# A change to a kernel

A Trainium2 kernel in Tile. Each change is traced through the code before it is run; then its result is given, and at the end why.

## The inputs

From the reference program:

~~~python
D_MODEL = 1024
BATCH = 1
SEQ = 256
DEPTH = 1
PLE_DIM = 256
EPS = 1e-6
GLA_HEADS = 4
GLA_DK = 64
GLA_DV = 128
GLA_LOWRANK = 16
GLA_TAU = 16.0
GLA_CHUNK = 64
DIFF_HEADS = 4
DIFF_DH = 64
DIFF_DV = 2 * DIFF_DH
ROPE_THETA = 500000.0
ROPE_DIM = DIFF_DH // 4
Q_BLOCK = 128
N_GROUPS = 4
EXPERTS_PER_GROUP = 8
N_EXPERTS = N_GROUPS * EXPERTS_PER_GROUP
TOP_K = 2
D_EXPERT = 256
SPLIT_SIZES = (
    GLA_HEADS * GLA_DK,
    GLA_HEADS * GLA_DK,
    GLA_HEADS * GLA_DV,
    GLA_HEADS * GLA_DV,
    GLA_LOWRANK,
    DIFF_HEADS * 2 * DIFF_DH,
    DIFF_HEADS * 2 * DIFF_DH,
    DIFF_HEADS * DIFF_DV,
    D_MODEL,
    D_MODEL,
)
D_IN = sum(SPLIT_SIZES)
kernel_name = "hybrid_gla_diffattn_hmoe_block"
~~~

The reference program's inputs, by name, type and shape:

~~~text
x: float32 [1, 256, 1024]
p: float32 [1, 1, 256, 256]
positions: int32 [1, 256]
attn_norm: float32 [1, 1024]
w_in: float32 [1, 1024, 5136]
w_a2: float32 [1, 16, 256]
b_a: float32 [1, 256]
gla_norm: float32 [1, 128]
lambda_q1: float32 [1, 64]
lambda_k1: float32 [1, 64]
lambda_q2: float32 [1, 64]
lambda_k2: float32 [1, 64]
diff_subln: float32 [1, 128]
w_branch_a: float32 [1, 512, 1024]
w_branch_b: float32 [1, 512, 1024]
w_out: float32 [1, 1024, 1024]
ffn_norm: float32 [1, 1024]
w_router_group: float32 [1, 1024, 4]
b_router_group: float32 [1, 4]
w_router_expert: float32 [1, 1024, 32]
b_router_expert: float32 [1, 32]
w_gate: float32 [1, 32, 1024, 256]
w_up: float32 [1, 32, 1024, 256]
w_down: float32 [1, 32, 256, 1024]
w_ple: float32 [1, 256, 1024]
ple_norm: float32 [1, 1024]
w_ple_gate: float32 [1, 1024, 1024]
final_norm: float32 [1024]
~~~

## The kernel

This version passes the check below. Parts that the changes do not touch are left out, as marked.

~~~python
from contextlib import ExitStack
import numpy as np
import concourse.bass as bass
import concourse.tile as tile
from concourse import mybir
from concourse.masks import make_identity
from concourse._compat import with_exitstack
F32 = mybir.dt.float32
F32R = mybir.dt.float32r
BF16 = mybir.dt.bfloat16
I32 = mybir.dt.int32
U32 = mybir.dt.uint32
AF = mybir.ActivationFunctionType
ALU = mybir.AluOpType
AX = mybir.AxisListType
PSUM = bass.MemoryType.PSUM
P = 128
T = 256
NT = T // P
D = 1024
KC = D // P
EPS = 1e-6
LAMBDA_INIT = 0.2
NEG = -3.0e38
NE = 32
CAP = 32
NQ = NE // 4
FE = 256
NSLOT = 22
NFREE = NSLOT - 12
ROWS = 8
EVERY = 3
W1, W2 = 4, 3
SG = 54
LG0, LG1, LG2 = 1, 1, 1
LATE = 2
WARM = 1, 2, 2, 2
LAG = 7
DUM1, DUM2, DUM3 = 5, 3, 0
C_GQK, C_GV, C_GR, C_AL = 0, 512, 1024, 1536
C_DQ, C_DK, C_DV, C_GA, C_GB = 1552, 2064, 2576, 3088, 4112
class Ordered:
    def __init__(self, tc, engine):
        self.tc, self.engine, self.on = tc, engine, True
    def __getattr__(self, name):
        def call(*args, **kwargs):
            ins = getattr(self.engine, name)(*args, **kwargs)
            return self.tc.keep_in_program_order(ins) if self.on else ins
        return call
@with_exitstack
# ... lines 51 to 56 left out
):
# ... lines 58 to 61 left out
    cst = ctx.enter_context(tc.tile_pool(name="cst", bufs=1))
    slots = ctx.enter_context(tc.tile_pool(name="slots", bufs=1))
    psa = ctx.enter_context(tc.tile_pool(name="psa", bufs=4, space=PSUM))
    psb = ctx.enter_context(tc.tile_pool(name="psb", bufs=4, space=PSUM))
    stage, ext = ExitStack(), []
    wst = stage.enter_context(tc.tile_pool(name="wst", bufs=3))
    def slot(k, shape, dtype, name):
        return (ext[0] if k == NSLOT else slots).tile([P] + shape, dtype, tag=f"S{k}", name=name)
    def by_rows(a):
        return a.rearrange("q (p r) -> q p r", r=ROWS)
    def by_runs(t, n):
        return xh[:, t, :].rearrange("q (r p) -> q p r", r=ROWS)[:, n * 64:(n + 1) * 64, :]
    def acc_bank(name):
        return psa.tile([P, 512], F32, tag="pa", name=name)
    def bank(name):
        return psb.tile([P, 512], F32, tag="pb", name=name)
    V, A, E, Y, Q = (Ordered(tc, e) for e in (nc.vector, nc.scalar, nc.tensor, nc.sync, nc.gpsimd))
    def col(t, a):
        return a[:, t:t + 1]
    xh = cst.tile([P, NT, D], F32, name="xh")
    xn = slot(NSLOT - 1, [NT, D], F32, "xn")
    tmp = slot(9, [2048], F32, "tmp")
    early = slot(6, [2048], F32, "early")
    xsq, g_attn, invf = early[:, 0:D], early[:, 1024:1032], early[:, 1032:1040]
    ang, rnd, tmpa = [early[:, 1080 + 16 * i:1096 + 16 * i].rearrange("p (t j) -> p t j", t=NT) for i in range(3)]
    posT, lsum = early[:, 1072:1074], early[:, 1074:1076]
    av, vecs = tmp[0:KC, 1664:1792], tmp[0:10, 1536:1664]
    posi, posf = tmp[0:NT, 1280:1408].bitcast(I32), tmp[0:NT, 1408:1536]
    wa2, alT = tmp[:, 1024:1280], tmp[:, 1792:2048]
    babc = tmp[:, 0:256]
    lams = tmp[:, 256:512].rearrange("p (i n) -> p i n", i=4)
    rts = tmp[:, 512:1024].rearrange("p (i h n) -> p i h n", i=4, h=16)
    def load_x(t, n):
        Y.dma_start(xn[:, t, n * 512:(n + 1) * 512], xs[t * P:(t + 1) * P, n * 512:(n + 1) * 512])
    load_x(0, 0)
    Y.dma_start(av, attn_norm[0].rearrange("(k p) -> k p", p=P))
    load_x(1, 0)
    Q.dma_start(posi, positions[0].rearrange("(t p) -> t p", p=P))
    wr = cst.tile([P, KC, 40], F32, name="wr")
    brt = cst.tile([P, 40], F32, name="brt")
    warm = cst.tile([P, 1], F32, name="warm")
    V.memset(warm, 0.0)
    A.activation(warm, warm, AF.Sin)
    V.memset(early[:, 0:512], 1.0)
    pw = bank("warm")
    for _ in range(2):
        E.matmul(pw[:, 0:432], early[:, 0:P], early[:, 0:432], start=True, stop=True)
    ident = cst.tile([P, P], F32, name="ident")
    make_identity(nc, ident)
    halfpi = cst.tile([P, 1], F32, name="halfpi")
    Q.memset(halfpi, float(np.float32(np.pi / 2)))
    for j in range(8):
        Q.memset(invf[:, j:j + 1], float(np.float32(500000.0 ** (-j / 8.0))))
    msk = slot(10, [4, P], F32, "msk")
    tri, tru, gmask = msk[:, 0, :], msk[:, 1, :], msk[:, 2:4, :]
    Q.memset(tri, 1.0 / 16.0)
    Q.affine_select(tri, tri, pattern=[[1, P]], compare_op=ALU.is_ge, fill=0.0, base=0, channel_multiplier=-1)
    Q.memset(tri[0:64, 64:128], 0.0)
    Q.memset(tru, 1.0 / 16.0)
    Q.affine_select(tru, tru, pattern=[[-1, P]], compare_op=ALU.is_gt, fill=0.0, base=0, channel_multiplier=1)
    Q.memset(tru[64:128, 0:64], 0.0)
    ind = cst.tile([P, 2], F32, name="ind")
    Q.memset(ind, 0.0)
    Q.memset(ind[0:64, 0:1], 1.0 / 16.0)
    Q.memset(ind[64:128, 1:2], 1.0 / 16.0)
    Q.memset(gmask, 1.0)
    Q.affine_select(gmask, gmask, pattern=[[0, 2], [1, P]], compare_op=ALU.is_ge, fill=0.0, base=0, channel_multiplier=-1)
    Q.memset(gmask[0:64, :, 64:128], 0.0)
    cmask = cst.tile([P, P], F32, name="cmask")
    Q.memset(cmask, 0.0)
    Q.affine_select(cmask, cmask, pattern=[[-1, P]], compare_op=ALU.is_ge, fill=NEG, base=0, channel_multiplier=1)
# ... lines 133 to 135 left out
    iota = cst.tile([P, NE], F32, name="iota")
    Q.iota(iota, pattern=[[1, NE]], base=0, channel_multiplier=0, allow_small_or_imprecise_dtypes=True)
    def rsqrt_steps(y, ss, scale):
        n = y.shape[-1]
        v = cst.tile([P, 8], F32, tag="rs_v", name="rs_v", bufs=2)[:, 0:n]
        a = cst.tile([P, 8], F32, tag="rs_a", name="rs_a", bufs=2)[:, 0:n]
# ... lines 142 to 146 left out
        for _ in range(3):
            yield 1
            if n == 1:
                V.scalar_tensor_tensor(a, y, v, y, ALU.mult, ALU.mult)
            else:
                V.tensor_tensor(a, y, y, ALU.mult)
                V.tensor_tensor(a, a, v, ALU.mult)
            V.scalar_tensor_tensor(y, a, 1.5, y, ALU.add, ALU.mult)
    def rsqrt(ss, n, scale, name):
        y = cst.tile([P, n], F32, tag=f"rs_{name}", name=f"{name}_y")
        for _ in rsqrt_steps(y, ss, scale):
            pass
        return y
    ring = list(range(11, NSLOT - 2)) + [NSLOT - 1, 2, 5, 3, 6, 8, 7, 4, 9, 10, NSLOT - 2, 1, 0, NSLOT]
    ring2 = ring[:15] + ring[19:-1]
    tiles = []
# ... lines 163 to 168 left out
    def slot_of(i):
        return ring[i] if i < len(ring) else ring2[(i - len(ring)) % len(ring2)]
    halves = []
    def refill(n=1, whole=True):
        for _ in range(n):
            i = next(order, None)
            if i is None:
                break
            wt = slot(slot_of(i), [4, 512], F32, f"wt{i}")
            flat = wt.rearrange("p a b -> p (a b)").rearrange("p (k n) -> p k n", k=2)
            kind, q, j = tiles[i]
            if kind == "gu":
                dst = wt.rearrange("p a b -> p (a b)").rearrange("p (r f) -> p r f", r=ROWS)
                wtiles[tiles[i]] = dst
                src = (w_gate, w_up)[j // 4][4 * q + j % 4].rearrange("(p r) f -> p r f", r=ROWS)
                halves.extend([(dst, src)] if whole else [(dst[:, r:r + 4], src[:, r:r + 4]) for r in (0, 4)])
            elif kind == "dq":
                dst = wt.rearrange("p a b -> p (a b)").rearrange("p (e n) -> p e n", e=8)
                wtiles[tiles[i]] = dst
                src = w_down[4 * q:4 * q + 4, :, j * 256:(j + 1) * 256].rearrange("e (k p) n -> p (e k) n", p=P)
                halves.extend((dst[:, 4 * e:4 * e + 4, :], src[:, 4 * e:4 * e + 4, :]) for e in range(2))
            else:
                wtiles[tiles[i]] = flat
                src = w_down[4 * q + j].rearrange("(p k) n -> p k n", p=P) if kind == "d" else \
                    w_ple_gate[j * 256:(j + 1) * 256, :].rearrange("(k p) n -> p k n", p=P)
                halves.extend([(flat, src)] if whole and kind == "d" else [(flat[:, k, :], src[:, k, :]) for k in range(2)])
        while whole and halves:
            Y.dma_start(*halves.pop(0))
    def split(hi, lo, src, gain):
        if gain is None:
            return (A.activation(hi, src, AF.Copy),
                    V.tensor_tensor(lo, src, hi.bitcast(F32), ALU.subtract))
        return (A.activation(hi, src, AF.Copy, scale=gain),
                V.scalar_tensor_tensor(lo, src, gain, hi.bitcast(F32), ALU.mult, ALU.subtract))
    xT = [slot(i, [KC, T], F32R, f"xT{i}") for i in range(2)]
    sinT = cst.tile([P, NT, 8], F32, name="sinT")
    cosT = cst.tile([P, NT, 8], F32, name="cosT")
    def wait(n):
        for _ in range(n):
            yield 1
    def small_loads():
        yield from wait(6)
        for dst, src in ((g_exp, ffn_norm[0].rearrange("(p r) -> p r", r=ROWS)), (babc, b_a.to_broadcast([P, 256])), (vecs[0:8, :], ffn_norm[0].rearrange("(k p) -> k p", p=P)), (vecs[8:9, :], gla_norm), (vecs[9:10, :], diff_subln),
                         *((lams[:, j, :], l.to_broadcast([P, 64])) for j, l in enumerate((lambda_q1, lambda_k1, lambda_q2, lambda_k2)))):
            yield 1
            Y.dma_start(dst, src)
    def rope_steps():
        yield from wait(W1)
        V.tensor_copy(posf, posi)
        yield 1
        pp = bank("pp")
        E.transpose(pp[:, 0:2], posf, ident[0:NT, 0:NT])
        V.tensor_copy(posT, pp[:, 0:2])
        for t in range(NT):
            Q.tensor_scalar(ang[:, t, :], invf, posT[:, t:t + 1], None, ALU.mult)
        MAGIC = 12582912.0
        Q.tensor_scalar(rnd, ang, float(np.float32(1.0 / (2 * np.pi))), MAGIC, ALU.mult, ALU.add)
        Q.tensor_scalar(rnd, rnd, MAGIC, None, ALU.subtract)
        c1 = 201.0 / 32.0
        c2 = 253.0 / 131072.0
        c3 = float(np.float32(2 * np.pi - c1 - c2))
        for c in (c1, c2, c3):
            Q.tensor_scalar(tmpa, rnd, -c, None, ALU.mult)
            Q.tensor_tensor(ang, ang, tmpa, ALU.add)
        Q.tensor_scalar(ang, ang, 3.1415925, -3.1415925, ALU.min, ALU.max)
        yield from wait(W2)
        A.activation(sinT, ang, AF.Sin)
        A.activation(ang, ang, AF.Abs)
        A.activation(cosT, ang, AF.Sin, scale=-1.0, bias=halfpi)
        yield 1
    pv = bank("pv")
    E.transpose(pv[:, 0:8], av, ident[0:8, 0:8])
    V.tensor_copy(g_attn, pv[:, 0:8])
    xps = {}
    def x_transposed(q):
        for t in range(NT):
            xps[q, t] = bank(f"pxT{t}{q}")
            for j in range(4):
                E.transpose(xps[q, t][:, j * P:(j + 1) * P], xn[:, t, (4 * q + j) * P:(4 * q + j + 1) * P], ident)
    def x_parts(k, ts=range(NT)):
        q, j = k // 4, k % 4
        if (q, 0) not in xps:
            x_transposed(q)
        for t in ts:
            split(xT[0][:, k, t * P:(t + 1) * P], xT[1][:, k, t * P:(t + 1) * P], xps[q, t][:, j * P:(j + 1) * P], g_attn[:, k:k + 1])
    scr = cst.tile([P, P], BF16, name="scr")
    ssx = cst.tile([P, NT], F32, name="ssx")
    rstd = []
    ready = []
    def until(what):
        while what not in ready:
            yield 1
    def x_norm():
        yield from wait(4)
        for t in range(NT):
            yield 1
            A.activation(xsq, xn[:, t, :], AF.Square, accum_out=ssx[:, t:t + 1])
        rstd.append(cst.tile([P, NT], F32, name="rstd"))
        yield 1
        yield from rsqrt_steps(rstd[0], ssx, 1.0 / D)
        yield 1
        A.activation(gqk[0], gqk_acc[0], AF.Copy, scale=col(0, rstd[0]))
        V.tensor_scalar(gqk[1], gqk_acc[1], col(1, rstd[0]), None, ALU.mult)
        ready.append("rstd")
    units, raws, parts, fill = [], {}, {}, list(range(NFREE))
    back, side = lanes = [[], []]
    more = slot(NSLOT - 2, [4, 512], F32, "more_r")
    def raw_load(i):
        if i < len(units) and i not in raws and i not in parts and i >= state["i"]:
            src, kc, n, name = units[i][0]
            raws[i] = wst.tile([P, kc, n], F32, tag="w_raw", name=f"{name}_r", bufs=4) if (i + 2) // 4 % 2 else \
                more[:, (i + 2) % 4, :].rearrange("p (k n) -> p k n", k=kc)
            Y.dma_start(raws[i], src.rearrange("(k p) n -> p k n", p=P))
    def part(i):
        if i < len(units) and i not in parts:
            src, kc, n, name = units[i][0]
            if i == 0:
                x_parts(0, [0])
            elif i < KC:
                x_parts(i)
            if units[i][3]:
                tag, bufs = ("w_raw",) * 2 if i == state.get("last") else ("w_h", "w_l"), 4 if i == state.get("last") else None
                parts[i] = [wst.tile([P, kc, n], F32R, tag=tag[c], name=f"{name}_{'hl'[c]}", bufs=bufs) for c in range(2)]
                split(parts[i][0], parts[i][1], raws.pop(i), None)
            else:
                parts[i] = raws.pop(i)
            if i == 0:
                x_parts(0, [1])
    def step(n=1, lane=0):
        for _ in range(n):
            gens = lanes[lane]
            while gens:
                try:
                    waits[lane] = next(gens[0]) or 2
                    break
                except StopIteration:
                    gens.pop(0)
    def both(*gens):
        gens = list(gens)
        while gens:
            for g in list(gens):
                try:
                    next(g)
                except StopIteration:
                    gens.remove(g)
            yield 1
    def run(upto):
        while state["i"] < upto:
            i = state["i"]
            for a in range(8):
                raw_load(i + a)
                if a < 3:
                    part(i + a)
            units[i][1](parts.pop(i))
            state["i"] = i + 1
            part(i + 3)
            raw_load(i + 8)
            if units[i][2]:
                units[i][2]()
            for lane in range(2):
                waits[lane] -= 1
                if waits[lane] <= 0:
                    waits[lane] = 2
                    step(lane=lane)
            if KC <= i < state.get("quiet", i + 1) and i % EVERY == EVERY - 1:
                if fill and not halves:
                    fill.pop()
                    refill(whole=False)
                if halves:
                    Y.dma_start(*halves.pop(0))
    state = {"i": 0}
    waits = [2, 2]
    def mm3(acc, a, b, first, last):
        E.matmul(acc, a[0], b[0], start=first, stop=False)
        E.matmul(acc, a[1], b[0], start=False, stop=False)
        E.matmul(acc, a[0], b[1], start=False, stop=last)
    def stream(aT, nk, w, c0, name, done, mk=acc_bank):
        acc = []
        def emit(k):
            def f(ws):
                if k == 0:
                    acc.extend(mk(f"{name}_{t}") for t in range(NT))
                for t in range(NT):
                    mm3(acc[t], [a[:, k, t * P:(t + 1) * P] for a in aT], [w_[:, 0, :] for w_ in ws], k == 0, k == nk - 1)
            return f
        for k in range(nk):
            units.append(((w[k * P:(k + 1) * P, c0:c0 + 512], 1, 512, f"{name}_{k}"), emit(k),
                          (lambda: done(acc)) if k == nk - 1 else None, True))
    def proj(c0, dst, name, then=None):
        def done(acc):
            for t in range(NT):
                A.activation(dst[t], acc[t], AF.Copy, scale=col(t, rstd[0]))
            if then is not None:
                back.append(then())
        stream(xT, KC, w_in, c0, name, done)
    gq = slot(2, [4, 512], F32, "gq")
    gqk, gv = [gq[:, t, :] for t in range(NT)], [gq[:, 2 + t, :] for t in range(NT)]
    glc = slot(5, [2048], F32, "glc")
    xl = glc[:, 0:512].rearrange("p (t n) -> p t n", t=NT)
    la = glc[:, 512:1024].rearrange("p (t n) -> p t n", t=NT)
    eb = glc[:, 1024:1792].rearrange("p (i n) -> p i n", i=3)
    ke = glc[:, 1792:2048]
    gqk_acc = []
    stream(xT, KC, w_in, C_GQK, "gqk", gqk_acc.extend)
    for i in range(2):
        raw_load(i)
    for t in range(NT):
        load_x(t, 1)
    def x_copied():
        for n in range(2):
            for t in range(NT):
                yield 2
                cs = slice(n * 512, (n + 1) * 512)
                A.activation(by_runs(t, n), by_rows(xn[:, t, cs]), AF.Copy)
    gains = cst.tile([P, 10], F32, name="gains")
    g_ffn, g_gla = gains[:, 0:8], gains[:, 8:9]
    g_exp = cst.tile([P, KC], F32, name="g_exp")
    g_diff = cst.tile([P, 1], F32, name="g_diff")
    nlam = cst.tile([P, 1], F32, name="nlam")
    def small_steps():
        pv = bank("pv2")
        E.transpose(pv[:, 0:10], vecs, ident[0:10, 0:10])
        V.tensor_copy(gains, pv[:, 0:10])
        V.tensor_scalar(g_diff, gains[:, 9:10], 1.0 - LAMBDA_INIT, None, ALU.mult)
        V.tensor_tensor(lams[:, 0::2, :], lams[:, 0::2, :], lams[:, 1::2, :], ALU.mult)
        V.tensor_reduce(lsum, lams[:, 0::2, :], AX.X, ALU.add)
        yield 1
        A.activation(lsum, lsum, AF.Exp)
        V.tensor_tensor(nlam, lsum[:, 1:2], lsum[:, 0:1], ALU.subtract)
        V.tensor_scalar(nlam, nlam, LAMBDA_INIT, None, ALU.subtract)
        yield 1
# ... lines 400 to 402 left out
    def forget(k0):
        def f(ws):
            if k0 == 0:
                pal.append(bank("pal"))
            for c in range(2):
                for k in range(4):
                    E.matmul(pal[0][32 * k:32 * k + 32, 0:T], ws[:, k, 0:32], xT[c][:, k0 + k, :].bitcast(F32),
                             start=k0 == c == 0, stop=k0 > 0 and c == 1)
            if k0:
                V.tensor_copy(alT, pal[0][:, 0:T])
        return f
    def log_gate():
        yield from until("rstd")
        for t in range(NT):
            pl = bank(f"pl{t}")
            E.matmul(pl[:, 0:256], alT[:, t * P:(t + 1) * P], wa2, start=True, stop=True)
            V.scalar_tensor_tensor(xl[:, t, :], pl[:, 0:256], col(t, rstd[0]), babc, ALU.mult, ALU.add)
        V.scalar_tensor_tensor(la, xl, -1.0, xl, ALU.mult, ALU.max)
        A.add_instruction(mybir.InstLoadActFuncSet(name=nc.get_next_instruction_name(), act_func_set_id=6))
        yield LG0
        A.activation(la, la, AF.Exp, scale=-1.0)
        yield LG1
        A.activation(la, la, AF.Ln, bias=1.0)
        yield LG2
        V.scalar_tensor_tensor(la, xl, 0.0, la, ALU.min, ALU.subtract)
        ready.append("la")
    for k0 in range(0, KC, 4):
        units.append(((w_in[k0 * P:(k0 + 4) * P, C_AL:C_AL + P], 4, P, f"w_al{k0}"), forget(k0),
                      (lambda: side.extend([log_gate(), x_copied()])) if k0 else None, False))
    gla = slot(3, [2048], F32, "gla")
    sts = gla[:, 0:1536].rearrange("p (i h j v) -> p i h j v", i=3, h=2, j=2)
    qd = gla[:, 1536:2048].rearrange("p (i n) -> p i n", i=2)
    glb = slot(4, [4, 4, P], F32, "glb")
    osl = slot(6, [4, 4, P], F32, "osl")
    oa, ob = [osl[:, t] for t in range(NT)], [osl[:, 2 + t] for t in range(NT)]
    decT = cst.tile([P, 2, 2 * NT], F32, name="decT")
    states = [None]
    Q.memset(gla[:, 0:1536], 0.0)
    Q.memset(glb[:, 0:2], 0.0)
    attT, qdT = [glb[:, t] for t in range(NT)], []
    ssa = cst.tile([P, NT, 4], F32, name="ssa")
    def gla_steps():
        yield from until("la")
        for t in range(NT):
            pb = bank(f"pb{t}")
            E.matmul(pb[:, 0:256], tri, la[:, t, :], start=True, stop=True)
            E.matmul(pb[:, 256:512], tru, la[:, t, :], start=True, stop=True)
            pd = bank(f"pd{t}")
            for hp in range(2):
                E.matmul(pd[:, 2 * hp:2 * hp + 2], la[:, t, hp * P:(hp + 1) * P], ind, start=True, stop=True)
            A.activation(decT[:, :, 2 * t:2 * t + 2], pd[:, 0:4].rearrange("p (h c) -> p h c", h=2), AF.Exp)
            A.activation(eb[:, 0, :], pb[:, 0:256], AF.Exp)
            A.activation(eb[:, 1, :], pb[:, 0:256], AF.Exp, scale=-1.0)
            A.activation(eb[:, 2, :], pb[:, 256:512], AF.Exp)
            V.scalar_tensor_tensor(qd[:, 0, :], gqk[t][:, 0:256], 0.125, eb[:, 0, :], ALU.mult, ALU.mult)
            V.tensor_tensor(qd[:, 1, :], gqk[t][:, 256:512], eb[:, 1, :], ALU.mult)
            Q.tensor_tensor(ke, gqk[t][:, 256:512], eb[:, 2, :], ALU.mult)
            yield
            pq = bank(f"pq{t}")
            for i in range(2):
                for hp in range(2):
                    E.transpose(pq[:, (2 * i + hp) * P:(2 * i + hp + 1) * P], qd[:, i, hp * P:(hp + 1) * P], ident)
            qkT = glb[:, 2 + t].rearrange("p (a b) c -> p a b c", a=2)
            V.tensor_copy(glb[:, 2 + t], pq.rearrange("p (a c) -> p a c", a=4))
            qdT.append(qkT)
            yield
            pas = [bank(f"pa{t}{j}") for j in range(2)]
            for hp in range(2):
                for j in range(2):
                    r = slice(64 * j, 64 * j + 64)
                    E.matmul(pas[j][:, hp * P:(hp + 1) * P], qkT[r, 1, hp, :], qkT[r, 0, hp, :], start=True, stop=True)
            for j in range(2):
                V.copy_predicated(attT[t][:, j::2, :], gmask.bitcast(I32), pas[j][:, 0:256].rearrange("p (h c) -> p h c", h=2))
            yield 1
            for c in range(2 if t < NT - 1 else 1):
                rc = slice(64 * c, 64 * c + 64)
                pu = bank(f"pu{t}{c}")
                for h in range(4):
                    E.matmul(pu[64 * (h % 2):64 * (h % 2) + 64, (h // 2) * P:(h // 2 + 1) * P],
                                     ke[rc, h * 64:(h + 1) * 64], gv[t][rc, h * P:(h + 1) * P], start=True, stop=True)
                st = sts[:, 2 * t + c]
                for j in range(2):
                    r = slice(64 * j, 64 * j + 64)
                    for hp in range(2):
                        src = pu[r, hp * P:(hp + 1) * P]
                        if states[-1] is None:
                            V.tensor_copy(st[r, hp, j, :], src)
                        else:
                            V.scalar_tensor_tensor(st[r, hp, j, :], states[-1][r, hp, j, :],
                                                           decT[r, hp, 2 * t + c:2 * t + c + 1], src, ALU.mult, ALU.add)
                states.append(st)
            yield
        for t in range(NT):
            po = bank(f"po{t}")
            cs = [c for c in range(2) if states[2 * t + c] is not None]
            def intra(h, c=None):
                r = slice(0, P) if c is None else slice(64 * c, 64 * c + 64)
                E.matmul(po[r, h * P:(h + 1) * P], attT[t][:, h, r], gv[t][:, h * P:(h + 1) * P], start=h == 0,
                                 stop=h == 3 and c not in cs)
            for h in range(3):
                intra(h)
            for c in range(2):
                intra(3, c)
            for c in cs:
                for hp in range(2):
                    E.matmul(po[64 * c:64 * c + 64, hp * 256:(hp + 1) * 256], qdT[t][:, 0, hp, 64 * c:64 * c + 64],
                                     states[2 * t + c][:, hp].rearrange("p j v -> p (j v)"), start=False, stop=hp == 1)
            for h in range(4):
                A.activation(scr, po[:, h * P:(h + 1) * P], AF.Square, accum_out=ssa[:, t, h:h + 1])
            V.tensor_copy(oa[t].rearrange("p h v -> p (h v)"), po)
            yield 1
        fill.append(0)
    proj(C_GV, gv, "gv", gla_steps)
    dqk_s = slot(7, [NT, 2, 8, 64], F32, "dqk")
    dqk = [dqk_s[:, t] for t in range(NT)]
    dvs = slot(8, [4, 512], F32, "dvs")
    dv, sr = [dvs[:, t] for t in range(NT)], [dvs[:, 2 + t] for t in range(NT)]
    ssb = cst.tile([P, NT, 4], F32, name="ssb")
    def rotate():
        for t in range(NT):
            x1 = dqk[t].rearrange("p a h d -> p (a h) d")[:, :, 0:8]
            x2 = dqk[t].rearrange("p a h d -> p (a h) d")[:, :, 8:16]
            cb = cosT[:, t, :].unsqueeze(1).to_broadcast([P, 16, 8])
            sbc = sinT[:, t, :].unsqueeze(1).to_broadcast([P, 16, 8])
            rt = [rts[:, i] for i in range(4)]
            Q.tensor_tensor(rt[0], x1, cb, ALU.mult)
            Q.tensor_tensor(rt[1], x2, sbc, ALU.mult)
            Q.tensor_tensor(rt[2], x2, cb, ALU.mult)
            Q.tensor_tensor(rt[3], x1, sbc, ALU.mult)
            Q.tensor_tensor(x1, rt[0], rt[1], ALU.subtract)
            Q.tensor_tensor(x2, rt[2], rt[3], ALU.add)
        return diff_steps()
    def diff_steps():
        dTs = slot(3, [2, NT, 4, P], F32, "dTs")
        yield 1
        for t in range(NT):
            for i in range(2):
                pt = bank(f"pdT{t}{i}")
                for h in range(4):
                    E.transpose(pt[:, h * P:(h + 1) * P], dqk[t][:, i, 2 * h:2 * h + 2, :].rearrange("p c d -> p (c d)"), ident)
                V.tensor_copy(dTs[:, i, t], pt.rearrange("p (h t) -> p h t", h=4))
                yield 1
# ... lines 545 to 547 left out
        mx = cst.tile([P, NT, 8], F32, name="mx")
        sm = cst.tile([P, NT, 8], F32, name="sm")
        def scores(t):
# ... lines 551 to 553 left out
            for g in range(ng // 2):
                pps = [bank(f"psc{t}{g}{c}") for c in range(2)]
                for j in range(per):
                    h = g * per + j
                    for c in range(2):
                        r = slice(64 * c, 64 * c + 64)
                        E.matmul(pps[c][:, j * nk * P:(j + 1) * nk * P], dTs[r, 0, t, h, :], dTs[r, 1, 0:nk, h, :], start=True, stop=True)
                for c in range(2):
                    pv3 = pps[c].rearrange("p (j k) -> p j k", j=per)
                    hs = slice(4 * c + g * per, 4 * c + (g + 1) * per)
                    sl = s[:, hs, :]
                    if nk > 1:
                        A.activation(sl[:, :, 0:(nk - 1) * P], pv3[:, :, 0:(nk - 1) * P], AF.Copy)
                    V.tensor_tensor(sl[:, :, (nk - 1) * P:], pv3[:, :, (nk - 1) * P:], cmask.unsqueeze(1).to_broadcast([P, per, P]), ALU.add)
                    V.tensor_reduce(mx[:, t, hs], sl, AX.X, ALU.max)
                    V.tensor_scalar(mx[:, t, hs], mx[:, t, hs], -0.125, None, ALU.mult)
                    yield 1
        def exps(t):
            for hc in range(8):
                A.activation(ss[t][:, hc, :], ss[t][:, hc, :], AF.Exp, scale=0.125, bias=mx[:, t, hc:hc + 1], accum_out=sm[:, t, hc:hc + 1])
                if hc % 2:
                    yield 1
        def weights(t):
            s = ss[t]
            V.reciprocal(sm[:, t], sm[:, t])
            V.tensor_scalar(sm[:, t, 4:8], sm[:, t, 4:8], nlam, None, ALU.mult)
            for h in range(4):
                V.tensor_scalar(s[:, 4 + h, :], s[:, 4 + h, :], sm[:, t, 4 + h:5 + h], None, ALU.mult)
                V.scalar_tensor_tensor(s[:, h, :], s[:, h, :], sm[:, t, h:h + 1], s[:, 4 + h, :], ALU.mult, ALU.add)
                yield 1
        def outputs(t):
            nk, s, wT = t + 1, ss[t], wTs[t]
            for kt in range(nk):
                pt = bank(f"pwT{t}{kt}")
                for h in range(4):
                    E.transpose(pt[:, h * P:(h + 1) * P], s[:, h, kt * P:(kt + 1) * P], ident)
                V.tensor_copy(wT[:, kt], pt.rearrange("p (h t) -> p h t", h=4))
                yield 1
            yield 1
            po = bank(f"pob{t}")
            for h in range(4):
                for kt in range(nk):
                    E.matmul(po[:, h * P:(h + 1) * P], wT[:, kt, h, :], dv[kt][:, h * P:(h + 1) * P],
                             start=kt == 0, stop=kt == nk - 1)
            V.tensor_copy(ob[t].rearrange("p h v -> p (h v)"), po)
            for h in range(4):
                A.activation(scr, po[:, h * P:(h + 1) * P], AF.Square, accum_out=ssb[:, t, h:h + 1])
                if h == 1:
                    yield 1
# ... lines 603 to 616 left out
    def gate_r(acc):
        for t in range(NT):
            A.activation(sr[t], acc[t], AF.Copy, scale=col(t, rstd[0]))
        back.append(head_steps(1))
    def gate_r_steps():
        sgr.append(slot(7, [NT, 512], F32, "sgr"))
        for t in range(NT):
            yield 1
            A.activation(sgr[0][:, t, :], sr[t], AF.Sigmoid)
    def gate_ab(b, n):
        def done(acc):
            if b == n == 0:
                side.append(gate_r_steps())
                side.append(head_steps(0))
            for t in range(NT):
                A.activation(sg[t][:, b, n * 512:(n + 1) * 512], acc[t], AF.Sigmoid, scale=col(t, rstd[0]))
        return done
    oTs, sgr = {}, []
    def head_steps(b):
        o, ss = ((oa, ssa), (ob, ssb))[b]
        r = cst.tile([P, 4 * NT], F32, name=f"ro{b}")
        yield from rsqrt_steps(r, ss.rearrange("p t h -> p (t h)"), 1.0 / P)
        for t in range(NT):
            (Q, V)[b].tensor_tensor(o[t], o[t], r[:, 4 * t:4 * t + 4].unsqueeze(2).to_broadcast([P, 4, P]), ALU.mult)
            if b == 0:
                Q.tensor_tensor(o[t], o[t], sr[t].rearrange("p (h v) -> p h v", h=4), ALU.mult)
# ... lines 643 to 647 left out
        for t in range(NT):
            pt = bank(f"poT{t}{b}")
            for h in range(4):
                E.transpose(pt[:, h * P:(h + 1) * P], o[t][:, h, :], ident)
            sl = [oT[:, i, :, t * P:(t + 1) * P] for i in range(2)]
            split(sl[0], sl[1], pt.rearrange("p (h t) -> p h t", h=4), (g_gla, g_diff)[b])
            yield 2
    stream(xT, KC, w_in, C_GR, "gr", gate_r)
    for n in range(2):
        for b in range(2):
            stream(xT, KC, w_in, (C_GA, C_GB)[b] + n * 512, f"sg{b}{n}", gate_ab(b, n))
    run(SG)
    A.activation(warm, warm, AF.Sigmoid)
    run(len(units) - 12)
    Q.memset(wr[:, :, 4:8], 0.0)
    Q.memset(brt[:, 4:8], NEG)
    Y.dma_start(wr[:, :, 0:4], w_router_group[0].rearrange("(p r) g -> p r g", r=ROWS))
    Y.dma_start(wr[:, :, 8:40], w_router_expert[0].rearrange("(p r) g -> p r g", r=ROWS))
    Q.tensor_tensor(wr, wr, g_exp.unsqueeze(2).to_broadcast([P, KC, 40]), ALU.mult)
    Y.dma_start(brt[:, 0:4], b_router_group.to_broadcast([P, 4]))
    Y.dma_start(brt[:, 8:40], b_router_expert.to_broadcast([P, NE]))
    run(len(units) - 4)
    for lane in (1, 0):
# ... lines 671 to 674 left out
    def branch(b, n):
        def done(acc):
            for t in range(NT):
                sl = sg[t][:, b, n * 512:(n + 1) * 512]
                V.tensor_tensor(sl, acc[t], sl, ALU.mult)
            if b == 1:
                back.append(merge_steps(n))
        return done
    def merge_steps(n):
        if n == 0:
            mT.extend(slot(i, [KC, T], F32R, f"mT{i}") for i in range(2))
        for t in range(NT):
            sl = sg[t][:, 0, n * 512:(n + 1) * 512]
            V.tensor_tensor(sl, sl, sg[t][:, 1, n * 512:(n + 1) * 512], ALU.add)
        yield 5 - n
        for t in range(NT):
            pt = bank(f"pmT{t}{n}")
            for j in range(4):
                k = 4 * n + j
                E.transpose(pt[:, j * P:(j + 1) * P], sg[t][:, 0, k * P:(k + 1) * P], ident)
            sl = [mT[i][:, 4 * n:4 * n + 4, t * P:(t + 1) * P] for i in range(2)]
            split(sl[0], sl[1], pt.rearrange("p (k t) -> p k t", k=4), None)
# ... lines 697 to 705 left out
    def inv_root(y, ms):
        V.scalar_tensor_tensor(y, ms[0], EPS, ms[1], ALU.add, ALU.add)
        Q.tensor_tensor(y, y, mhalf, ALU.pow)
    def norm2(t):
        inv_root(col(t, rstd2), (ss2[:, t, 0:1], ss2[:, t, 1:2]))
    ss2 = cst.tile([P, NT, 2], F32, name="ss2")
    ph1, h1T = {}, {}
    def h1_half(t, n):
        cs = slice(n * 512, (n + 1) * 512)
        V.tensor_tensor(by_runs(t, n), by_rows(accw[t][n]), by_runs(t, n), ALU.add)
    def h1_turn(t, n, copy=None):
        ph1[t, n] = bank(f"ph1T{t}{n}")
        for j in range(4):
            k = 4 * n + j
            E.transpose(ph1[t, n][:, j * P:(j + 1) * P], xh[:, t, k * P:(k + 1) * P], ident)
        h1T[t, n] = wst.tile([P, 1, 512], F32, tag="w_raw", name=f"h1T{t}{n}", bufs=4)
        if (t, n) == (1, 1):
            V.tensor_copy(h1T[t, n][:, 0, :], ph1[t, n])
        else:
            A.activation(h1T[t, n][:, 0, :], ph1[t, n], AF.Copy)
    def h1_square(t, n):
        A.activation(accw[t][n], xh[:, t, n * 512:(n + 1) * 512], AF.Square, scale=1.0 / 32, accum_out=ss2[:, t, n:n + 1])
    def out_mm(t, n, k, ws):
        mm3(accw[t][n], [a[:, k, t * P:(t + 1) * P] for a in mT], [w_[:, 0, :] for w_ in ws], k == 0, k == KC - 1)
    def out_unit(k, n):
        def f(ws):
            if k == 0 and n == 0:
                accw.extend([acc_bank(f"wo{m}_{t}") for m in range(2)] for t in range(NT))
            if 2 * k + n < 2 * KC - 3:
                for t in range(NT):
                    out_mm(t, n, k, ws)
# ... lines 737 to 755 left out
        return f
    for k in range(KC):
        for n in range(2):
            units.append(((w_out[k * P:(k + 1) * P, n * 512:(n + 1) * 512], 1, 512, f"wo{n}_{k}"), out_unit(k, n),
                          (lambda: fill.extend(range(2))) if (k, n) == (1, 1) else None, True))
    state["last"] = len(units) - 1
    state["quiet"] = len(units) - 8
# ... lines 763 to 768 left out
    def logits(t, n):
        for j in range(4):
            k = 4 * n + j
            E.matmul(prs[t][:, 0:40], h1T[t, n][:, 0, j * P:(j + 1) * P], wr[:, k, :], start=k == 0, stop=k == KC - 1)
    logits(0, 0)
    h1_turn(1, 0)
# ... lines 775 to 783 left out
    ext.append(ctx.enter_context(tc.tile_pool(name="ext", bufs=1, reuse_waits="tile")))
    refill()
    Y.on = False
    wk = ctx.enter_context(tc.tile_pool(name="wk", bufs=1, reuse_waits="tile"))
    misc = wk.tile([P, D], F32, name="misc")
# ... lines 789 to 791 left out
    def xg_tile(name):
        return wk.tile([P, KC, P], F32, tag="xg", name=name)
    def ys_tile(q):
        if q < 2:
            return wk.tile([P, D], F32, tag="xg", name=f"ys{q}")
        if not late_s:
            late_s.append(slot(NSLOT, [4, 512], F32, "late"))
        return late_s[0][:, 0:2, :].rearrange("p a b -> p (a b)")
    onesb = wk.tile([P, P], BF16, name="onesb")
    Q.memset(onesb, 1.0)
    trib = scr
    Q.affine_select(trib, onesb, pattern=[[1, P]], compare_op=ALU.is_ge, fill=0.0, base=0, channel_multiplier=-1)
    def transposed(dst, t, name):
        for q in range(2):
            pt = bank(f"{name}{t}{q}")
            for j in range(4):
                k = 4 * q + j
                E.transpose(pt[:, j * P:(j + 1) * P], xh[:, t, k * P:(k + 1) * P], ident)
            V.tensor_tensor(dst[:, 4 * q:4 * q + 4, :], pt.rearrange("p (k t) -> p k t", k=4),
                                    g_exp[:, 4 * q:4 * q + 4].unsqueeze(2).to_broadcast([P, 4, P]), ALU.mult)
    lg = wk.tile([P, NT, 40], F32, name="lg")
    Mb = wk.tile([P, NT, NE], BF16, name="Mb")
    comb = wrf[:, 0:64].rearrange("p (t e) -> p t e", t=NT)
    rk = wk.tile([P, NT, NE], F32, name="rk")
    def sm(shape, name, dt=F32):
        return wk.tile([P] + shape, dt, name=f"r_{name}")
# ... lines 818 to 822 left out
    def one_hot(q, t):
        if q not in dfs:
            dfs[q] = wk.tile([P, NT, 4, CAP], BF16, tag="df", name=f"df{q}")
            pqs[q] = wk.tile([P, NT, 4 * CAP], F32, tag="pq", name=f"pq{q}")
        df = dfs[q][:, t]
        yield V.tensor_tensor(df, rk[:, t, 4 * q:4 * q + 4].unsqueeze(2).to_broadcast([P, 4, CAP]),
                              iota[:, 0:CAP].unsqueeze(1).to_broadcast([P, 4, CAP]), ALU.subtract)
        yield V.tensor_scalar(pqs[q][:, t, :], df.rearrange("p e s -> p (e s)"), 1.0, col(t, rstd2), ALU.is_equal, ALU.mult)
    def gather(q, t):
        if q not in pgs:
            pgs[q] = [bank(f"pxg{q}{kk}") for kk in range(2)]
        for kk in range(2):
            for j in range(4):
                k = 4 * kk + j
                E.matmul(pgs[q][kk][:, j * P:(j + 1) * P], xh[:, t, k * P:(k + 1) * P], pqs[q][:, t, :],
                         start=t == 0 and j == 0, stop=t == NT - 1 and j == 3)
                yield 1
    def route(t):
        yield V.scalar_tensor_tensor(lg[:, t, :], prs[t][:, 0:40], col(t, rstd2), brt, ALU.mult, ALU.add)
        yield V.max(g8[:, t, :], lg[:, t, 0:8])
        yield V.max_index(gi8[:, t, :], g8[:, t, :], lg[:, t, 0:8])
        yield V.tensor_tensor(pen[:, t, :], iota[:, 0:4], gi8[:, t, 0:1].to_broadcast([P, 4]), ALU.not_equal)
        yield V.scalar_tensor_tensor(em[:, t, :].rearrange("p (g j) -> p g j", g=4), pen[:, t, :].unsqueeze(2).to_broadcast([P, 4, 8]),
                                     NEG, lg[:, t, 8:40].rearrange("p (g j) -> p g j", g=4), ALU.mult, ALU.add)
        yield V.max(e8[:, t, :], em[:, t, :])
        yield V.max_index(ei8[:, t, :], e8[:, t, :], em[:, t, :])
        yield V.tensor_tensor(oh[:, t], iota.unsqueeze(1).to_broadcast([P, 2, NE]), ei8[:, t, 0:2].unsqueeze(2).to_broadcast([P, 2, NE]),
                              ALU.is_equal)
        yield V.tensor_tensor(Mb[:, t, :], oh[:, t, 0, :], oh[:, t, 1, :], ALU.add)
        sl = pk[:, t * NE:(t + 1) * NE]
        for u in range(t):
            E.matmul(sl, onesb, Mb[:, u, :], start=u == 0, stop=False)
        E.matmul(sl, trib, Mb[:, t, :], start=t == 0, stop=True)
        ready.append(f"pk{t}")
        keep_warm((DUM2, DUM3)[t])
        yield V.tensor_tensor(rk[:, t, :], sl, Mb[:, t, :], ALU.mult)
        yield from one_hot(0, t)
        for i, _ in enumerate(gather(0, t)):
            if i > 2:
                yield from until("pk1")
    def keep_warm(n):
        idle = bank("idle") if n else None
        for _ in range(n):
            E.matmul(idle[:, 0:P], ident, ident, start=True, stop=True)
    keep_warm(DUM1)
    routes = [route(t) for t in range(NT)]
    for _ in range(LAG):
        next(routes[0])
    while routes:
        for r in list(routes):
            if next(r, None) is None:
                routes.remove(r)
    def late():
        ngm, gex, gp = sm([NT, 1], "ngm"), sm([8], "gex"), sm([NT], "gp")
        nem, pe, pw = sm([NT, 1], "nem"), sm([NT, 2], "pe"), sm([NT], "pw")
        A.activation(ngm, g8[:, :, 0:1], AF.Copy, scale=-1.0)
        A.activation(nem, e8[:, :, 0:1], AF.Copy, scale=-1.0)
        for t in range(NT):
            A.activation(gex, lg[:, t, 0:8], AF.Exp, bias=ngm[:, t, :], accum_out=gp[:, t:t + 1])
            A.activation(pe[:, t, :], e8[:, t, 0:2], AF.Exp, bias=nem[:, t, :], accum_out=pw[:, t:t + 1])
        V.tensor_tensor(pw, pw, gp, ALU.mult)
        V.reciprocal(pw, pw)
        V.tensor_tensor(pe, pe, pw.unsqueeze(2).to_broadcast([P, NT, 2]), ALU.mult)
        V.tensor_tensor(oh, oh, pe.unsqueeze(3).to_broadcast([P, NT, 2, NE]), ALU.mult)
        V.tensor_tensor(comb, oh[:, :, 0, :], oh[:, :, 1, :], ALU.add)
    def counts():
        pc = bank("pc")
        for t in range(NT):
            E.matmul(pc[:, 0:NE], onesb, Mb[:, t, :], start=t == 0, stop=t == NT - 1)
        cmax = wk.tile([P, 1], F32, name="cmax")
        over = wk.tile([P, 1], I32, name="over")
        V.tensor_reduce(cmax, pc[:, 0:NE], AX.X, ALU.max)
        V.tensor_scalar(over, cmax, CAP + 0.5, None, ALU.is_gt)
        return over
# ... lines 897 to 929 left out
    def ple_steps():
# ... lines 931 to 939 left out
        one = cmask[0:64, :]
# ... lines 941 to 954 left out
        sse = wk.tile([P, NT, 2], F32, name="sse")
# ... lines 956 to 972 left out
        pw = pwb.rearrange("p (t e s) -> p t e s", t=NT, e=4)
# ... lines 974 to 1041 left out
        py = [bank(f"py{q}{n}") for n in range(2)]
# ... lines 1043 to 1066 left out
    one1 = wk.tile([P, 1], F32, name="one1")
    Q.memset(one1, 1.0)
    last_h, last_o = misc[:, 0:512], slot(NSLOT, [2 * LATE, P], F32R, "oT_last")
    for c in range(LATE):
# ... lines 1071 to 1073 left out
        wsl[q] = wk.tile([P, 1], F32, name=f"wsl{q}")
    last_ys, hn_ = [], []
    first = tiles.index(("gu", NQ - 1, 6))
    def own_order():
        hn_.append(slot(slot_of(first - 4), [NT, D], F32, "hn"))
        for t in range(NT):
            for n in range(2):
                cs = slice(n * 512, (n + 1) * 512)
                V.tensor_tensor(by_rows(hn_[0][:, t, cs]), by_rows(yp[t][n]), by_runs(t, n), ALU.add)
    def outs_of(c, i):
        if not last_ys:
            last_ys.append(wk.tile([P, 2, 2, 256], F32R, tag="xg", name="ys_last"))
        return [last_ys[0][:, (LATE * i + c) % 2, j, :] for j in range(2)]
    def down(c, i):
        q = NQ - LATE + c
        wt, py = wtiles.pop(("dq", q, i)), bank(f"pyq{c}{i}")
        for f in range(2):
            for e in range(4):
                E.matmul(py[32 * e:32 * e + 32, 0:256], hTs[q][:, f, 32 * e:32 * e + 32], wt[:, 2 * e + f, :],
                         start=f == 0, stop=f == 1)
        split(*outs_of(c, i), py[:, 0:256], None)
# ... lines 1095 to 1097 left out
    V.on = A.on = E.on = Q.on = True
    h2T = [slot((ring[15], ring[17])[c], [KC, T], F32R, f"h2T{c}") for c in range(2)]
    pg, wgs, pzs = {}, {}, {}
    def scatter(c, i):
        if c == 0:
            pzs[i] = bank(f"pz{i}")
        for t in range(NT):
            for j, y in enumerate(outs_of(c, i)):
                E.matmul(pzs[i][:, t * 256:(t + 1) * 256], oTs_[NQ - LATE + c][:, t, :], y,
                         start=c == t == j == 0, stop=c == LATE - 1 and t == j == 1)
        if c == LATE - 1:
            sl = hn[:, :, i * 256:(i + 1) * 256]
            V.tensor_tensor(sl, pzs[i].rearrange("p (t n) -> p t n", t=NT), sl, ALU.add)
    def wg_parts(i):
        raw = wtiles.pop(("wg", 0, i))
        wgs[i] = [slot(slot_of(first + 2 * i + c), [2, D], F32R, f"wg{i}{c}") for c in range(2)]
        for k in range(2):
            A.activation(wgs[i][0][:, k, :], raw[:, k, :], AF.Copy)
        return [lambda k=k: V.tensor_tensor(wgs[i][1][:, k, :], raw[:, k, :], wgs[i][0][:, k, :].bitcast(F32), ALU.subtract)
                for k in range(2)]
    def turn(i):
        pt = bank(f"ph2T{i}")
        for j in range(2):
            for t in range(NT):
                E.transpose(pt[:, j * T + t * P:j * T + (t + 1) * P], hn[:, t, (2 * i + j) * P:(2 * i + j + 1) * P], ident)
        los = wg_parts(i)
        los[0]()
        split(*[h[:, 2 * i:2 * i + 2, :].rearrange("p k t -> p (k t)") for h in h2T], pt, None)
        los[1]()
    def gate(i, k, c, t, n):
        if (t, n) not in pg:
            pg[t, n] = acc_bank(f"pg{t}{n}")
        E.matmul(pg[t, n], h2T[c == 1][:, 2 * i + k, t * P:(t + 1) * P], wgs[i][c == 2][:, k, n * 512:(n + 1) * 512],
                 start=i == k == c == 0, stop=i == 3 and k == 1 and c == 2)
# ... lines 1132 to 1146 left out
    sso = [[wk.tile([P, 1], F32, name=f"sso{t}{j}") for j in range(2 + t)] for t in range(NT)]
    ro = [wk.tile([P, 1], F32, name=f"ro_{t}") for t in range(NT)]
    b00, b01, b10, h0, h1 = (0, 0, 512, 0), (0, 512, 1024, 1), (1, 0, 512, 0), (1, 512, 768, 1), (1, 768, 1024, 2)
    def at(p_):
        t, a, b, j = p_
        return pg[t, a // 512][:, a % 512:a % 512 + b - a]
    def sig(p_):
        A.activation(at(p_), at(p_), AF.Sigmoid)
    def mul(p_):
        t, a, b, j = p_
        V.tensor_tensor(at(p_), at(p_), ple[:, t, a:b], ALU.mult)
    def add(p_):
        t, a, b, j = p_
        V.tensor_tensor(hn[:, t, a:b], at(p_), hn[:, t, a:b], ALU.add)
    def square(p_):
        t, a, b, j = p_
        A.activation(pg[0, 0][:, 0:b - a], hn[:, t, a:b], AF.Square, scale=1.0 / 32, accum_out=sso[t][j])
    def square_v(p_):
        t, a, b, j = p_
        V.scalar_tensor_tensor(pg[0, 1][:, 0:b - a], hn[:, t, a:b], 1.0 / D, hn[:, t, a:b], ALU.mult, ALU.mult,
                               accum_out=sso[t][j])
    def normed(t, a, b, engine=Q):
        engine.tensor_tensor(sgs[:, t, a:b], hn[:, t, a:b], rows[:, 1, a:b], ALU.mult)
    def scaled(t, a, b, queue=Y):
        sl = sgs[:, t, a:b]
        A.activation(sl, sl, AF.Copy, scale=ro[t])
        queue.dma_start(outs[t * P:(t + 1) * P, a:b], sl)
    def finished(t, a, b):
        sl = hn[:, t, a:b]
        V.scalar_tensor_tensor(sl, sl, ro[t], rows[:, 1, a:b], ALU.mult, ALU.mult)
        Y.dma_start(outs[t * P:(t + 1) * P, a:b], sl)
    def root(t):
        if t:
            V.tensor_tensor(sso[t][0], sso[t][0], sso[t][1], ALU.add)
        inv_root(ro[t], (sso[t][0], sso[t][-1]))
# ... lines 1182 to 1191 left out
_INS = ['x', 'p', 'positions', 'attn_norm', 'w_in', 'w_a2', 'b_a', 'gla_norm', 'lambda_q1', 'lambda_k1',
# ... lines 1193 to 1195 left out
_OUTS = [((1, 256, 1024), 'float32')]
def kernel(**inputs):
# ... lines 1198 to 1204 left out
    for name in _INS:
        a = _np.ascontiguousarray(inputs[name])
        arrays[f"in_{name}_dram"] = a
        args.append(nc.dram_tensor(f"in_{name}_dram", a.shape, _mybir.dt.from_np(a.dtype), kind="ExternalInput").ap())
    for i, (shape, dtype) in enumerate(_OUTS):
        dt = _mybir.dt.from_np(_np.dtype(dtype))
        args.append(nc.dram_tensor(f"out_{i}_dram", shape, dt, kind="ExternalOutput").ap())
# ... lines 1212 to 1217 left out
~~~

## The check

Each version is built for the chip and then run in the instruction-level simulator with its race detector on. The run must end, and the outputs must be finite and agree with the reference within bounds. A version can fail by a data race, a semaphore race, a deadlock, NaN or inf, wrong values, a read of memory that it has not written, or a refusal by the build. The simulator fills memory that was never written with NaN and refuses most reads of bytes that still belong to an earlier tile. Tile gives a tile its slot at its first write; tiles of one tag take their slots in the order in which the code first writes them, while other ready work may be reordered; a deadlock over slots is found when the kernel is built.

## Change 1, to the kernel above

~~~diff
--- before.py
+++ after.py
@@ -95,17 +95,15 @@
         Y.dma_start(xn[:, t, n * 512:(n + 1) * 512], xs[t * P:(t + 1) * P, n * 512:(n + 1) * 512])
     load_x(0, 0)
     Y.dma_start(av, attn_norm[0].rearrange("(k p) -> k p", p=P))
-    load_x(1, 0)
     Q.dma_start(posi, positions[0].rearrange("(t p) -> t p", p=P))
     wr = cst.tile([P, KC, 40], F32, name="wr")
     brt = cst.tile([P, 40], F32, name="brt")
     warm = cst.tile([P, 1], F32, name="warm")
     V.memset(warm, 0.0)
+    pw = bank("warm")
+    for n in (496, 496, 64):
+        E.matmul(pw[:, 0:n], warm.to_broadcast([P, P]), warm.to_broadcast([P, n]), start=True, stop=True)
     A.activation(warm, warm, AF.Sin)
-    V.memset(early[:, 0:512], 1.0)
-    pw = bank("warm")
-    for _ in range(2):
-        E.matmul(pw[:, 0:432], early[:, 0:P], early[:, 0:432], start=True, stop=True)
     ident = cst.tile([P, P], F32, name="ident")
     make_identity(nc, ident)
     halfpi = cst.tile([P, 1], F32, name="halfpi")
@@ -244,7 +242,11 @@
         for t in range(NT):
             xps[q, t] = bank(f"pxT{t}{q}")
             for j in range(4):
-                E.transpose(xps[q, t][:, j * P:(j + 1) * P], xn[:, t, (4 * q + j) * P:(4 * q + j + 1) * P], ident)
+                src, dst = xn[:, t, (4 * q + j) * P:(4 * q + j + 1) * P], xps[q, t][:, j * P:(j + 1) * P]
+                if q == 0:
+                    E.matmul(dst, src, ident, start=True, stop=True)
+                else:
+                    E.transpose(dst, src, ident)
     def x_parts(k, ts=range(NT)):
         q, j = k // 4, k % 4
         if (q, 0) not in xps:
@@ -282,9 +284,7 @@
     def part(i):
         if i < len(units) and i not in parts:
             src, kc, n, name = units[i][0]
-            if i == 0:
-                x_parts(0, [0])
-            elif i < KC:
+            if 0 < i < KC:
                 x_parts(i)
             if units[i][3]:
                 tag, bufs = ("w_raw",) * 2 if i == state.get("last") else ("w_h", "w_l"), 4 if i == state.get("last") else None
@@ -293,7 +293,7 @@
             else:
                 parts[i] = raws.pop(i)
             if i == 0:
-                x_parts(0, [1])
+                x_parts(0)
     def step(n=1, lane=0):
         for _ in range(n):
             gens = lanes[lane]
@@ -370,8 +370,9 @@
     ke = glc[:, 1792:2048]
     gqk_acc = []
     stream(xT, KC, w_in, C_GQK, "gqk", gqk_acc.extend)
-    for i in range(2):
-        raw_load(i)
+    raw_load(0)
+    load_x(1, 0)
+    raw_load(1)
     for t in range(NT):
         load_x(t, 1)
     def x_copied():
@@ -495,18 +496,15 @@
         for t in range(NT):
             po = bank(f"po{t}")
             cs = [c for c in range(2) if states[2 * t + c] is not None]
-            def intra(h, c=None):
-                r = slice(0, P) if c is None else slice(64 * c, 64 * c + 64)
-                E.matmul(po[r, h * P:(h + 1) * P], attT[t][:, h, r], gv[t][:, h * P:(h + 1) * P], start=h == 0,
-                                 stop=h == 3 and c not in cs)
-            for h in range(3):
-                intra(h)
-            for c in range(2):
-                intra(3, c)
-            for c in cs:
-                for hp in range(2):
-                    E.matmul(po[64 * c:64 * c + 64, hp * 256:(hp + 1) * 256], qdT[t][:, 0, hp, 64 * c:64 * c + 64],
-                                     states[2 * t + c][:, hp].rearrange("p j v -> p (j v)"), start=False, stop=hp == 1)
+            rc = [slice(64 * c, 64 * c + 64) for c in range(2)]
+            for h in range(4):
+                for c in range(2):
+                    E.matmul(po[rc[c], h * P:(h + 1) * P], attT[t][rc[c], h, rc[c]], gv[t][rc[c], h * P:(h + 1) * P],
+                             start=h == 0, stop=h == 3 and c not in cs)
+            for hp in range(2):
+                for c in cs:
+                    E.matmul(po[rc[c], hp * 256:(hp + 1) * 256], qdT[t][:, 0, hp, rc[c]],
+                             states[2 * t + c][:, hp].rearrange("p j v -> p (j v)"), start=False, stop=hp == 1)
             for h in range(4):
                 A.activation(scr, po[:, h * P:(h + 1) * P], AF.Square, accum_out=ssa[:, t, h:h + 1])
             V.tensor_copy(oa[t].rearrange("p h v -> p (h v)"), po)
~~~

### Trace

1. The hunks, in order.
- Hunk 1: `load_x(1, 0)` leaves the start. The PE warm-up now reads `warm.to_broadcast` with n = 496, 496, 64 into `pw` (tag `pb`), before `A.activation(warm, warm, AF.Sin)`. `V.memset(early[:, 0:512], 1.0)` is removed (slot tag S6).
- Hunk 2: for q == 0 the transposes of `xn` into `xps[0, t]` become `E.matmul(dst, src, ident, start=True, stop=True)`.
- Hunks 3 and 4: `part(0)` calls `x_parts(0)` for both t, after the weight split.
- Hunk 5: `load_x(1, 0)` is issued between `raw_load(0)` and `raw_load(1)`.
- Hunk 6: the intra-chunk matmuls into `po` (tag `pb`) become 64-row by 64-column pieces per (h, c). The state matmuls loop hp outside, c inside.

2. Removed memset. Does anything read `early[:, 0:512]` unwritten?
- Its readers were the old warm-up matmuls, removed with it.
- `xsq = early[:, 0:D]` is only the output of `A.activation(xsq, xn[:, t, :], AF.Square, accum_out=...)`.
- `g_attn` (1024:1032), `invf` (1032:1040), `posT`, `lsum` and `ang` lie above column 512 and have their own writers before their readers.
- The first write of `early` is now `Q.memset(invf[:, j:j + 1], ...)`, still well before `osl` takes S6.
- The only wait that goes with the block is PE on that memset. Nothing unwritten is read.

3. New warm-up. `V.memset(warm, 0.0)` writes all 128 partitions of the one column before the matmuls read it.
- The output is at most 496 fp32 columns, inside the 512 of one bank.
- The three writes use the full array and come from PE in order, each with `start=True`. `pw` is never read.
- The `Sin` overwrites `warm` after PE reads it, a write-after-read on one tile that Tile tracks.
- Both operands step 0 along the free dimension, with partitions from dim 0. Is a step-0 fp32 operand legal on PE? The Trainium skill does not say, so this stays open as a possible refusal.

4. Matmul as transpose. The Trainium skill, "TensorE: Matmul & The Clock Gate", states that a matmul gives `lhsT.T @ rhs`.
- With `src` [128 tokens, 128 features] stationary and `ident` moving, `dst` = src.T, the same layout as before.
- j = 0..3 write columns 0:128 to 384:512 of one bank. Each `start=True` clears bits, not data, and nothing accumulates, so earlier blocks survive.
- The products are x·1 plus zeros, in fp32. All four are full-array writes, so there is a single row tile.

5. Who writes `xn[:, 1, 0:512]` before its first read?
- `x_transposed(0)` is first reached through `part(0)` inside `run(SG)`, long after hunk 5 traces `load_x(1, 0)`.
- q = 0 reads columns 0:512 of both t, loaded by `load_x(0, 0)` and `load_x(1, 0)`. q = 1 reads 512:1024 from `load_x(t, 1)`.
- The reads depend on the DMAs through the tile, not on queue position.
- `raw_load(0)`: (0+2)//4 % 2 = 0, so the target is `more[:, 2]`. `raw_load(1)` targets `more[:, 3]`. Neither waits on a `w_raw` slot, so the Sync queue is not blocked ahead of the moved load.

6. `part(0)` order. It now runs the split of `raws.pop(0)` into `w_h`/`w_l`, then `x_parts(0)` with `ts=range(NT)`.
- This writes `xT[c][:, 0, 0:128]` and `xT[c][:, 0, 128:256]` before `units[0][1]` runs `mm3` for k = 0.
- `part(1)` and `part(2)` call `x_parts(1)` and `x_parts(2)` as before, and `part(7)` is the last with i < KC.
- The tag `pb` sequence stays warm, pv, pxT00, pxT10: four tiles in four slots. Allocation order is unchanged, so no slot cycle is added.

7. Hunk 6, values. `attT[t]` is zeroed by `Q.memset(glb[:, 0:2], 0.0)` and filled under `gmask`.
- `gmask` is 0 below the diagonal (`affine_select`) and on `[0:64, :, 64:128]`. The off-diagonal 64×64 blocks are therefore zero, and dropping them loses nothing.
- Bits, t = 0: (h0,c0) with start clears quadrants 0-1 of the bank, and (h0,c1) clears quadrants 2-3. Neither touches the other's quadrants.
- h = 1, 2, 3 find their columns clear and overwrite, so all 512 columns on 128 partitions are written.
- `states` holds None plus three entries, so cs = [1] for t = 0 and [0, 1] for t = 1.
- The state matmuls add on set bits. `stop` falls at (h3,c0) for t = 0 and at hp == 1 otherwise, once per partition half. The arithmetic matches the old code.

8. Hunk 6, tile positions. The row tile comes from the operands' start partition and the column tile from the output's.
- c = 0: operands on partitions 0:64, output on 0:64, tile (0, 0).
- c = 1: operands on 64:128, output on 64:128, tile (64, 64).
- Eight matmuls alternate between these into the single bank `po`, with only PE queue order between them.
- The old `intra` read `attT[t][:, h, r]` and `gv[t][:, ...]` on all 128 partitions, so it used one row tile.
- The new code therefore puts different row tiles into one bank. Is that a bank conflict?

9. Testing it. The Trainium skill, "PSUM — Partial Sum Buffer", quotes the vendor that different row tiles cannot access one bank at once, and such matmuls can run concurrently.
- The same text gives the measured unit: two TensorE writes from different row tiles of one tiling mode raise the error when they go into one bank × quadrant. Its rule is to guard by bank × quadrant.
- Row tile 0 writes partitions 0:64 (quadrants 0, 1). Row tile 64 writes partitions 64:128 (quadrants 2, 3).
- For every h and both t these sets are disjoint, because `rc[c]` indexes the operands and the output alike.
- By contrast, `pas[j]` and `pps[c]` need separate banks because both of their row tiles write all 128 partitions.
- At quadrant granularity the pair does not collide. The coarser whole-bank wording leaves a residual risk.

10. Boundary from the intra matmuls to the state matmuls. The last intra, (h3,c1), is on rows 64:128 and writes columns 384:512 of quadrants 2-3.
- For t = 0 the next matmul, (hp0,c1), uses all 128 rows and writes columns 0:256 of quadrants 2-3. Is that a second row tile on the same quadrants?
- Its rows 0:128 include rows 64:128, so the two share array rows and are not disjoint row tiles. Matmuls start and finish in program order.
- For t = 1, (hp0,c0) on quadrants 0-1 follows likewise and overlaps rows 0:64.
- Among the state matmuls, c = 0 and c = 1 are column tiles on disjoint partitions, which may share a bank.
- The readers `A.activation(scr, po...)` and `V.tensor_copy(oa[t]..., po)` are unchanged and are serialised per bank by Tile.

11. Weighing. No fault is certain on the printed lines.
- Two risks remain, ranked by which is met first: a refusal of the step-0 PE operands (step 3), then a bank conflict if `po` is judged per whole bank (step 9).
- The riskiest new access is the alternating write into `po`. It is closed by `E.matmul(po[rc[c], h * P:(h + 1) * P], attT[t][rc[c], h, rc[c]], ...)`, which keeps each row tile on its own quadrants.
- The version is expected to pass, with a data race on `po` the likeliest failure otherwise.

Verdict before the run: it passes the check (chance of passing: 62 in 100).

### Result

The version passed the check.

## Why change 1 passed

A near version failed with a data race:

~~~text
PsumBankConflict: PSUM bank conflict (core 0): PE WRITE(po0_813) and the earlier PE WRITE(po0_813) both use PSUM bank 6, partitions 64-95, and nothing orders them: the earlier instruction is PE instruction #277 and engine PE is only synchronized with PE instructions through #242. PSUM collision: two Tensor Engine matmuls from different row tiles (stationary operands at SBUF partitions 64 and 0, tiling mode 64x64) write the same PSUM bank quadrant (partitions 64-127 and 64-127) without ordering. The PE array runs different row tiles of one tiling mode concurrently; on trn2 this is NRT error 1004 (PSUM_COLLISION) at 4 or more fp32 columns per matmul and silently wrong sums at 1-2 columns.
[cut]
~~~

From that version to this one:

~~~diff
--- before.py
+++ after.py
@@ -439,4 +439,5 @@
     decT = cst.tile([P, 2, 2 * NT], F32, name="decT")
     states = [None]
+    Q.memset(gla[:, 0:1536], 0.0)
     Q.memset(glb[:, 0:2], 0.0)
     attT, qdT = [glb[:, t] for t in range(NT)], []
@@ -502,10 +503,7 @@
                              start=h == 0, stop=h == 3 and c not in cs)
             for hp in range(2):
-                for j in range(2):
-                    for c in cs:
-                        h = 2 * hp + (j + c) % 2
-                        r = rc[h % 2]
-                        E.matmul(po[rc[c], h * P:(h + 1) * P], qdT[t][r, 0, hp, rc[c]], states[2 * t + c][r, hp, h % 2, :],
-                                 start=False, stop=hp == j == 1)
+                for c in cs:
+                    E.matmul(po[rc[c], hp * 256:(hp + 1) * 256], qdT[t][:, 0, hp, rc[c]],
+                             states[2 * t + c][:, hp].rearrange("p j v -> p (j v)"), start=False, stop=hp == 1)
             for h in range(4):
                 A.activation(scr, po[:, h * P:(h + 1) * P], AF.Square, accum_out=ssa[:, t, h:h + 1])
~~~

The riskiest place is bank `po`, which now takes writes from two row tiles. The rule comes from the message and from the measured case in the Trainium skill, "PSUM — Partial Sum Buffer": different row tiles of one tiling mode must not write one bank × quadrant unordered. That page also quotes the vendor with a coarser whole-bank rule, so message and quote disagree. This pattern on a chip: not run.

The intra matmuls use `rc[c]` for operands and output alike: row tile 0 writes partitions 0:64, row tile 64 writes 64:128. The state matmuls read `qdT[t][:, 0, hp, rc[c]]` on all 128 partitions, so they form one row tile in another tiling mode. Their sum is right because `Q.memset(gla[:, 0:1536], 0.0)` zeroes the state halves that `st[r, hp, j, :]` never writes.

In its state matmuls the near version picked operand rows by `r = rc[h % 2]` and output rows by `rc[c]`. For t = 0, cs = [1], hp = 0: j = 0 gives h = 1, rows 64:128; j = 1 gives h = 0, rows 0:64. Both write `po[64:128]` in 64x64 mode. This matches "partitions 64 and 0" on `po0_813`. The pair is likely these two, or intra (h3, c1) with the second.

The trace in hindsight. Step 9 decided it: row tiles were judged per bank × quadrant, and `rc[c]` keeps them disjoint.

Step 2 is false in "The only wait that goes with the block is PE on that memset". The `Square` into `xsq = early[:, 0:D]` also waited on that memset and on the old matmuls reading `early[:, 0:432]`. Those waits guarded nothing else.

Step 10 is right that the two "share array rows", but that this keeps them from colliding is its own inference. The message limits concurrency to one tiling mode, and the 128-row state matmul is not 64x64.

The result settles both doubts for the check only: the build accepts the `to_broadcast` PE operands, and the detector does not judge `po` per whole bank.

To carry over. When a matmul is split into 64-row pieces that share a PSUM bank, list each piece's operand start partition, tiling mode and output quadrants. Check that no two row tiles of one mode write the same quadrant without ordering.
